# A change to a kernel

A Trainium2 kernel in Tile. Each change is traced through the code before it is run; then its result is given, and at the end why.

## The inputs

From the reference program:

~~~python
D_MODEL = 1024
BATCH = 1
SEQ = 512
DEPTH = 1
CHUNK = 64
D_MIX = D_MODEL
D_MLSTM = D_MIX // 2
N_MLSTM_HEADS = 4
DH_MLSTM = D_MLSTM // N_MLSTM_HEADS
CONV_W = 4
D_GMLP = D_MIX - D_MLSTM
N_GMLP_GROUPS = 8
DG_GMLP = D_GMLP // N_GMLP_GROUPS
GMLP_BLOCK = 128
D_IN = 4 * D_MLSTM + 2 * N_MLSTM_HEADS + 2 * D_GMLP
N_EXPERT_GROUPS = 4
EXPERTS_PER_GROUP = 8
N_EXPERTS = N_EXPERT_GROUPS * EXPERTS_PER_GROUP
TOP_K = 2
D_FF_EXPERT = 512
MOE_BLOCK = 128
EPS = 1e-6
DEPTH_2 = 2
N_MIXERS = 2
N_HGRN_LAYERS = (DEPTH_2 + 1) // 2
N_ATTN_LAYERS = DEPTH_2 // 2
HGRN_EXPAND = 128
HGRN_HEADS = D_MODEL // HGRN_EXPAND
HGRN_KEY_DIM = HGRN_EXPAND
HGRN_VAL_DIM = D_MODEL // HGRN_HEADS
HGRN_QK_WIDTH = HGRN_HEADS * HGRN_KEY_DIM
HGRN_V_WIDTH = HGRN_HEADS * HGRN_VAL_DIM
HGRN_IN_WIDTH = 2 * HGRN_QK_WIDTH + 2 * HGRN_V_WIDTH
HGRN_CHUNK = 64
ATTN_HEAD_DIM = 128
DILATED_GROUPS = ((128, 1), (512, 4), (2048, 16))
HEADS_PER_GROUP = 4
N_GROUPS = len(DILATED_GROUPS)
def setup_inputs(seed=0):
    out = dict(first_inputs(seed))
    for name, value in second_inputs(seed + 1).items():
        if name != "x":
            out[name + "_2"] = value
    return out
def setup_inputs(seed=0):
    import zlib
    import numpy as np
    out = dict(_drawn_inputs(seed))
    spreads = {}
    factors = {'b_igate': 64.0,
     'g_gmlp_v': 128.384,
     'b_spatial': 200.0,
     'b_router_group': 3.001,
     'b_router_expert': 3.042,
     'norm_mix_2': 3.174,
     'norm_ffn_2': 3.084,
     'hgrn_lb_logits_2': 2.816,
     'hgrn_out_norm_2': 4.092,
     'final_norm_2': 7.119}
    for name, (base, spread) in spreads.items():
        noise = np.random.default_rng([zlib.crc32(name.encode()), seed]).standard_normal(out[name].shape)
        drawn = base * np.exp(spread * noise) if base else spread * noise
        out[name] = __import__('jax').numpy.asarray(drawn.astype(out[name].dtype))
    for name, factor in factors.items():
        out[name] = (out[name] * factor).astype(out[name].dtype)
    return out
~~~

## The kernel

This version passes the check below. Parts that the changes do not touch are left out, as marked.

~~~python
from contextlib import ExitStack
import math
import numpy as np
import concourse.bass as bass
import concourse.tile as tile
from concourse import mybir
import concourse._compat as _compat
def _warn_once_fixed(msg, *args, **kwargs):
    pass
_compat.warn_once_per_call_stack = _warn_once_fixed
_compat.log.warn_once_per_call_stack = _warn_once_fixed
FT = mybir.dt.float32
# ... lines 13 to 19 left out
PSUM = bass.MemoryType.PSUM
# ... lines 21 to 24 left out
class Kern:
    def __init__(s, tc, a):
        s.tc, s.nc, s.a = tc, tc.nc, a
        s.slot = 0
    def after(s, later, earlier):
        s.tc.add_manual_dep(later.ins, earlier.ins.name,
                            mybir.DependencyInfo(mybir.DependencyClass.NoSync, mybir.DependencyReason.DATA),
                            reason="issue order")
    def rsqrt(s, ss, scale, n, out=None, pool=None):
# ... lines 34 to 43 left out
        for _ in range(3):
# ... lines 45 to 51 left out
    def evac_split(s, H, L, src, g=None, eng=None, then=None):
        eng = eng or s.nc.vector
        if g is None:
            return s.nc.scalar.copy(H, src), eng.tensor_sub(L, src, H.bitcast(FT))
        else:
            r = s.nc.scalar.activation(H, src, AF.Copy, scale=g)
            if then:
                s.after(r, then)
            if eng is s.nc.vector:
                eng.scalar_tensor_tensor(L, src, g, H.bitcast(FT), op0=OP.mult, op1=OP.subtract)
            else:
                s.nc.scalar.activation(src, src, AF.Copy, scale=g)
                eng.tensor_sub(L, src, H.bitcast(FT))
    def wload(s, src, parts=None, w=None):
        if w is not None:
            s.nc.sync.dma_start(w, src)
# ... lines 68 to 70 left out
        if tag is None:
            w = []
            for i, nm in enumerate(("wH", "wL")):
                t = s.whl.tile([128, 1024], FR, name=nm)
                t = t.bitcast(FT)
                w.append(t)
# ... lines 77 to 79 left out
            w = pool.tile([128, 2048], FT, name="raw", tag=tag, bufs=1)
            to = [w[:, 0:1024], w[:, 1024:2048]]
        if parts is not None:
            for i in range(2):
                parts[i].append((to[i], src[:, i * 1024:(i + 1) * 1024]))
        elif tag is None:
            for i in range(2):
                s.nc.sync.dma_start(to[i], src[:, i * 1024:(i + 1) * 1024])
        else:
            s.nc.sync.dma_start(w, src)
        return w
    def wgain(s, src):
        pool, tag = s.slots[s.slot % len(s.slots)]
        s.slot += 1
        w = pool.tile([128, 2048], FT, name="raw", tag=tag, bufs=1)
        return s.row_bcast(w[:, 0:1024], src, 1024)
# ... lines 96 to 99 left out
    def wsplit(s, w, u, g=None, eng=None, then=None):
        with s.tc.high_priority(offset=s.ahead):
            H = s.whl.tile([128, 1024], FR, name="wH", bufs=s.wbufs)
# ... lines 103 to 114 left out
    def transpose_rows(s, h, i, x, halves=(0, 4), turns=None):
        nc = s.nc
        for k in halves:
            ps = s.ps.tile([128, 4, 128], FT, name="aux")
            for kk in range(4):
                t = nc.tensor.transpose(ps[:, kk, :], h[:, i, (k + kk) * 128:(k + kk + 1) * 128], s.ident)
                if turns is not None:
                    turns.append(t)
# ... lines 123 to 125 left out
    def row_scales(s, h, rc, i, c=None, then=None, halves=False):
# ... lines 127 to 135 left out
        else:
            r = nc.scalar.activation(sq, h[:, i], AF.Square, accum_out=ss)
            if then:
                s.after(r, then)
        s.rsqrt(ss, 1.0 / 1024, 1, out=rc[:, c:c + 1])
        return r
    def finish(s, h, pool, gain, out):
# ... lines 143 to 146 left out
            r = s.small.tile([128, 1], FT, name="r1")
# ... lines 148 to 151 left out
        def store(i, o, r, then=None):
            c, rows = split[i], slice(i * 128, (i + 1) * 128)
            if c:
                t = nc.scalar.activation(o[:, :c], o[:, :c], AF.Copy, scale=r)
                if then:
                    s.after(t, then)
# ... lines 158 to 163 left out
        o2, r2, _ = scale(2)
# ... lines 165 to 167 left out
    def spread(s, rc, pool, then=None):
        ps = s.ps.tile([128, 4, 128], FT, name="aux")
        for i in range(4):
            t = s.nc.tensor.transpose(ps[:, i], rc[:, i:i + 1].to_broadcast([128, 128]), s.ident)
            if then:
                s.after(t, then)
        rb = pool.tile([128, 512], FT, name="rb")
        s.nc.scalar.copy(rb, ps.rearrange("p a b -> p (a b)"))
        return rb
    def norm_x(s, h):
        x = s.split_x()
        rc = s.small.tile([128, 4], FT, name="rc", bufs=2)
        with s.tc.high_priority(offset=400):
            for i in range(4):
                s.transpose_rows(h, i, x)
# ... lines 183 to 191 stand in the diff
        out = []
        for _ in range(4):
            o = s.pm.tile([128, 512], FT, name="mm")
            out.append(o)
        aH, aL = act
        n = len(units) * 2
        W = dict(pre or {})
        def split(ui):
            if ui not in W:
                w, u = units[ui]
                W[ui] = s.wsplit(w, u, None if g is None else g[:, 2 * ui:2 * ui + 2])
            return W[ui]
        seen = [0] * 4
        s.mms = []
        for k, j in order or [(k, j) for k in range(n) for j in range(4)]:
# ... lines 207 to 217 left out
            for p, (l, r) in enumerate(ops):
                s.mms.append(nc.tensor.matmul(out[j], l, r, start=(seen[j] == 0 and p == 0),
# ... lines 220 to 222 left out
    def add_h(s, h, i, n, o, rc=None):
        hs = h[:, i, n * 512:(n + 1) * 512]
        with s.tc.high_priority(offset=s.evac):
# ... lines 226 to 229 left out
    def out_rows(s, h, w, act, k0=0, rc=None):
# ... lines 231 to 233 left out
        for i in range(4):
            js = slice(i * 128, (i + 1) * 128)
            for n in range(2):
                o = s.pm.tile([128, 512], FT, name="mm")
# ... lines 238 to 243 left out
    def out_tiles(s, h, ws, act, rc=None):
        W = [[s.wsplit(w, u) for u in range(2)] for w in ws]
        aH, aL = act
        for i in range(4):
            js = slice(i * 128, (i + 1) * 128)
            for n in range(2):
                o = s.pm.tile([128, 512], FT, name="mm")
                for k in range(4):
                    H, L = W[n][k // 2]
                    c = slice(k % 2 * 512, k % 2 * 512 + 512)
                    for p, (l, r) in enumerate(((aH, H), (aH, L), (aL, H))):
                        s.nc.tensor.matmul(o, l[:, k, js], r[:, c], start=(k == 0 and p == 0), stop=(k == 3 and p == 2))
                s.add_h(h, i, n, o, rc)
    def out_half(s, h, n, w, act, ks, rc=None, tiles=False):
        order = [(k, i) for i in range(4) for k in range(4)] if tiles else None
        o = s.dense(unit_list([w]), act, True, ks=ks, order=order)
# ... lines 260 to 266 stand in the diff
        return s.row_bcast(t, src, n)
def mixer(s, h, later):
    nc, a, tc = s.nc, s.a, s.tc
    v = nc.vector
    cst = s.mx
    x = s.split_x()
    parts = [[], []]
    Wv = [s.wload(a["w_in"][0], parts)]
    def rows(i):
        nc.sync.dma_start(h[:, i], a["x"][i * 128:(i + 1) * 128])
    rows(0)
    for i, p in enumerate(parts):
        nc.sync.dma_start(*p[0])
    for i in range(1, 4):
        rows(i)
    Wv.append(s.wload(a["w_in"][1]))
    zero = s.wk.tile([128, 512], BF, name="zero", tag="row")
    v.memset(zero, 0.0)
    def idle(n, then=None):
        pz = s.ps.tile([128, 512], FT, name="aux")
        for i in range(n):
            t = nc.tensor.matmul(pz, zero[:, 0:128], zero, start=True, stop=True)
            if then:
                s.after(t, then)
        return t
    g1 = s.col(cst, a["norm1_g"], 8, "g1")
    rc = s.small.tile([128, 4], FT, name="rc", bufs=2)
    s.turned = idle(9)
    turns, copied, pre = [], [], {}
    for i in range(4):
        copied.append(s.transpose_rows(h, i, x, turns=turns)[0])
        if not i:
            for r in turns:
                s.after(r, s.turned)
            idle(4, turns[-1])
# ... lines 302 to 320 stand in the diff
                            channel_multiplier=-1)
    va = cst.tile([128, 4, 4, 130], FT, name="va")
    v.memset(va[:, :, :, 128:130], 1.0)
    first = [(k + kk, i) for k in (0, 4) for i in range(4) for kk in range(4)]
    o = s.dense(unit_list(Wv), x, True, g=g1, order=first, pre=pre)
    for i in range(1, 4):
        for r in turns[8 * i:8 * i + 8]:
            s.after(r, s.mms[12 * i - 7])
    for i in range(4):
        nc.scalar.activation(va[:, i, :, 0:128], o[i].rearrange("p (h d) -> p h d", h=4), AF.Copy, scale=rc[:, i:i + 1])
    rb = s.spread(rc, cst)
    qk = cst.tile([128, 8, 512], FT, name="qk")
    xp = s.wk.tile([128, 2, 515], FT, name="xpad", tag="big", bufs=2)
    v.memset(xp[:, :, 0:3], 0.0)
    for c in range(2):
        o = s.dense(unit_list([s.wload(a["w_in"][2 * c + 2 + i]) for i in range(2)]), x, False, g=g1)
        for j in range(4):
# ... lines 338 to 341 left out
            v.tensor_scalar(acc, xq[:, 3:515], cv[:, f, 3:4], None, op0=OP.mult)
            for i in range(3):
                v.scalar_tensor_tensor(acc, xq[:, i:i + 512], cv[:, f, i:i + 1], acc, op0=OP.mult, op1=OP.add)
            nc.scalar.activation(qk[:, f], acc, AF.Silu)
    later()
    wH = s.whl.tile([128, 8, 128], FR, name="wH")
    wL = s.whl.tile([128, 8, 128], FR, name="wL")
    for k in range(8):
        s.evac_split(wH[:, k], wL[:, k], wif[:, k], g1[:, k:k + 1])
    gp = s.pm.tile([128, 512], FT, name="mm")
# ... lines 352 to 356 left out
    for b, dst in ((0, ir), (1, lf)):
        v.tensor_mul(dst, gp[32 * b:32 * b + 4], rb[32 * b:32 * b + 4])
        v.tensor_scalar(dst, dst, bif[0:4, b:b + 1], None, op0=OP.add)
# ... lines 360 to 363 left out
    ab = s.wk.tile([4, 512], FT, name="row")
    v.tensor_scalar(ab, lf, 0.0, None, op0=OP.min)
    t = s.wk.tile([4, 512], FT, name="row")
    v.scalar_tensor_tensor(t, ab, 2.0, lf, op0=OP.mult, op1=OP.subtract)
    nc.scalar.activation(t, t, AF.Exp)
    nc.scalar.activation(t, t, AF.Ln, bias=1.0)
    v.tensor_sub(lf, ab, t)
    M = cst.tile([4, 512], FT, name="M")
    v.tensor_tensor_scan(M, lf, ir, 0.0, op0=OP.add, op1=OP.max)
    ones = s.wk.tile([4, 512], FT, name="row")
    v.memset(ones, 1.0)
    rowA, colB = [], cst.tile([128, 4, 4], FT, name="colB")
    pc = s.ps.tile([128, 8, 4], FT, name="aux")
    for J in range(4):
        n = 512 - 128 * J
        r = s.wk.tile([4, 512], FT, name="rowA", tag="row")[:, :n]
        v.tensor_tensor_scan(r, ones[:, :n], lf[:, 128 * J:], 0.0, op0=OP.mult, op1=OP.add)
        cb = s.wk.tile([4, 128], FT, name="cb")
        v.tensor_sub(cb, ir[:, 128 * J:128 * J + 128], r[:, 0:128])
        v.tensor_sub(r, r, M[:, 128 * J:])
# ... lines 384 to 391 stand in the diff
    nc.scalar.activation(eM, pc[:, 4:8], AF.Exp, scale=-1.0)
    z = so.rearrange("p i (h d) -> p i h d", h=4)
    nq = cst.tile([128, 4, 4], FT, name="nq")
    for hd in range(4):
        PT = []
        for J in range(4):
            n = 512 - 128 * J
            S = s.ps.tile([128, 512], FT, name="aux")
            nc.tensor.matmul(S[:, :n], qk[:, 4 + hd, 128 * J:128 * J + 128], qk[:, hd, 128 * J:], start=True, stop=True)
            R = s.ps.tile([128, 512], FT, name="aux")
            nc.tensor.matmul(R[:, :n], sel[:, hd], rowA[J], start=True, stop=True)
            E = s.wk.tile([128, 512], FT, name="t2")
            nc.scalar.activation(E[:, :n], R[:, :n], AF.Exp, bias=colB[:, J, hd:hd + 1])
            nc.gpsimd.affine_select(E[:, 0:128], E[:, 0:128], pattern=[[1, 128]], compare_op=OP.is_ge, fill=0.0,
                                    base=0, channel_multiplier=-1)
            pt = s.wk.tile([128, n], FT, name=f"pt{J}")
            v.scalar_tensor_tensor(pt, S[:, :n], 128.0 ** -0.5, E[:, :n], op0=OP.mult, op1=OP.mult)
            PT.append(pt)
        for I0 in (0, 2):
            N = s.ps.tile([128, 2, 130], FT, name="aux")
            for I in (I0, I0 + 1):
                for J in range(I + 1):
                    nc.tensor.matmul(N[:, I - I0], PT[J][:, (I - J) * 128:(I - J + 1) * 128], va[:, J, hd],
                                     start=(J == 0), stop=(J == I))
# ... lines 416 to 425 left out
    for i in range(4):
        v.scalar_tensor_tensor(vg[:, i], vg[:, i], vr[:, i:i + 1], gv, op0=OP.mult, op1=OP.mult)
# ... lines 428 to 448 left out
    def y_T(src, k0):
        for e in range(4):
            ps = s.ps.tile([128, 512], FT, name="aux")
            for i in range(4):
                nc.tensor.transpose(ps[:, i * 128:(i + 1) * 128], src[:, i, e * 128:(e + 1) * 128], s.ident)
            s.evac_split(yT[0][:, k0 + e], yT[1][:, k0 + e], ps, gy[:, k0 + e:k0 + e + 1])
# ... lines 455 to 459 left out
    for g in range(8):
        gs = slice(g * 64, (g + 1) * 64)
        mx = s.ps.tile([128, 4, 64], FT, name="aux")
        nc.tensor.matmul(mx, wsp[:, g], vg[:, :, gs], start=True, stop=True)
        v.scalar_tensor_tensor(u[:, :, gs], mx, bs[:, g:g + 1], u[:, :, gs], op0=OP.add, op1=OP.mult)
# ... lines 465 to 476 left out
def pack_mixer(I):
# ... lines 478 to 484 left out
    wif = np.zeros((128, 8, 128), np.float32)
    wif[:, :, 0:4] = w[:, 2048:2052].reshape(8, 128, 4).transpose(1, 0, 2)
    wif[:, :, 32:36] = w[:, 2052:2056].reshape(8, 128, 4).transpose(1, 0, 2)
    d["w_if"] = wif
    d["b_if"] = c(np.stack([I["b_igate"][0], I["b_fgate"][0]], 1))
    d["conv"] = c(I["conv_qk"][0].reshape(4, 8, 128).transpose(2, 1, 0))
    d["g_y"] = c(np.concatenate([I["g_mlstm_out"][0], I["g_gmlp_out"][0]]).reshape(8, 128).T)
    d["g_gmlp_v"] = I["g_gmlp_v"][0]
    d["norm1_g"] = c(I["norm1_g"][0].reshape(8, 128).T)
    d["b_sp"] = c(I["b_spatial"][0].T)
    d["w_sp"] = c(I["w_spatial"][0].transpose(2, 0, 1))
    wo = I["w_out"][0].reshape(2, 4, 128, 2, 512).transpose(0, 3, 2, 1, 4)
    d["w_out"] = c(wo.reshape(4, 128, 2048))
    e = np.zeros((36, 4, 128), np.float32)
    for i in range(4):
        e[i, i] = e[32 + i, i] = 1
# ... lines 501 to 518 stand in the diff
    nc.gpsimd.tensor_copy(order[:, 0], tab[:, 2])
    nc.gpsimd.tensor_scalar(starts, tab[:, 0, 0:32], 1.0 / 128, None, op0=OP.mult)
    for k in range(8):
        v.tensor_scalar(wr[:, k], wr[:, k], g2[:, k:k + 1], None, op0=OP.mult)
    nc.gpsimd.memset(s.sd, 0.0)
    nc.gpsimd.tensor_copy(s.sd[:, :, 1], tab[:, 1, 0:4])
    nc.gpsimd.tensor_scalar(s.sd[:, :, 5], tab[:, 1, 0:4], -1024.0, None, op0=OP.add)
    return g2, wr, brt, tab, io, order, starts
def moe(s, h, tables, early):
    nc, a, tc = s.nc, s.a, s.tc
    v = nc.vector
    mo, wk, late, sd = s.mo, s.wk, s.late, s.sd
    g2, wr, brt, tab, io, order, starts = tables
    row = tab[:, 0]
    eid, movable, twice = row[:, 32:64], tab[:, 1, 32:64], tab[:, 1, 64:96]
    strict, ones = order[:, 0], order[:, 1]
# ... lines 535 to 538 left out
        return (late if other else s.rt).tile([128, 8, 128], FT, name="xg", bufs=1)
    first = [s.pm.tile([128, 4, 128], FT, name="gu", bufs=2) for _ in range(2)]
    rc = s.small.tile([128, 4], FT, name="rc", bufs=2)
    def columns(i):
        xt = features(i == 3)
        if i == 3:
            s.row_scales(h, rc, i)
        pt = []
        for k in (0, 4):
            ps = s.ps.tile([128, 4, 128], FT, name="aux")
            for kk in range(4):
                pt.append(nc.tensor.transpose(ps[:, kk, :], h[:, i, (k + kk) * 128:(k + kk + 1) * 128], s.ident))
            if k and i == 3:
                v.tensor_copy(xt[:, 4:8], ps)
            else:
                nc.scalar.copy(xt[:, k:k + 4], ps)
# ... lines 555 to 561 stand in the diff
    def in_order(*groups):
        for g, n in zip(groups, groups[1:]):
            for m in n:
                s.after(m, g[-1])
    lg, pen, l1 = T("lg", 4, 36), T("pen", 4, 4), T("l1", 4, 32)
    A = T("A", 4, 32, dt=BF)
    E = T("E", 2, 4, 32)
    gm, m1, m2, sm = T("gm", 4), T("m1", 4), T("m2", 4), T("sm", 3, 4)
    gl = lg[:, :, 0:4]
    def choose(i, pl):
        c = slice(i, i + 1)
        def maximum(x, powers, m, e, f):
            v.tensor_reduce(m[:, c], x, axis=AX.X, op=OP.max)
            v.scalar_tensor_tensor(e, x, m[:, c], powers, op0=OP.is_equal, op1=OP.mult, accum_out=sm[:, f, c])
        def first(out, e, f, op):
            v.tensor_scalar(out, e, 2.0, sm[:, f, c], op0=OP.mult, op1=op)
        l, p = l1[:, i], pen[:, i]
        v.scalar_tensor_tensor(lg[:, i], pl, rc[:, c], brt, op0=OP.mult, op1=OP.add)
        maximum(gl[:, i], row[:, 96:100], gm, p, 0)
        first(p, p, 0, OP.is_le)
        v.scalar_tensor_tensor(l.rearrange("p (g e) -> p g e", g=4), p[:, :, None].to_broadcast([128, 4, 8]), -1e30,
                               lg[:, i, 4:36].rearrange("p (g e) -> p g e", g=4), op0=OP.mult, op1=OP.add)
        for r, m in enumerate((m1, m2)):
            e = E[:, r, i]
            maximum(l, row[:, 64:96], m, e, 1 + r)
            first(e, e, 1 + r, OP.is_gt)
            if r == 0:
                v.scalar_tensor_tensor(l, e, -2e30, l, op0=OP.mult, op1=OP.add)
        return v.tensor_add(A[:, i], E[:, 0, i], E[:, 1, i])
    eg, pg, d, q = T("eg", 4, 4), T("pg", 4), T("d", 4), T("q", 4)
    def weigh(then, ranked):
        s.after(v.tensor_tensor(eg, gl, gm[:, :, None].to_broadcast([128, 4, 4]), op=OP.subtract), then)
        s.after(nc.scalar.activation(eg, eg, AF.Exp), ranked)
        s.after(v.tensor_sub(d, m2, m1), then)
        s.after(nc.scalar.activation(d, d, AF.Exp), ranked)
        s.after(nc.scalar.copy(sd[:, :, 0], rc), ranked)
        def rest(then):
            first = wk.tile([128, 4, 32], FT, name="first", tag="pq", bufs=1)
            v.tensor_tensor(first, E[:, 0], eid[:, None, :].to_broadcast([128, 4, 32]), op=OP.mult)
            v.tensor_reduce(sd[:, :, 2], first, axis=AX.X, op=OP.add)
            s.after(v.tensor_reduce(pg, eg, axis=AX.X, op=OP.add), then)
# ... lines 603 to 608 left out
    slot, sq = T("slot", 2, 4), T("sq", 5, 2, 4)
# ... lines 610 to 613 left out
        return wk.tile([128, 4, 128], FT, name="oh", bufs=2)
    oh = onehots()
    def place(i):
        p = s.pm.tile([128, 2, 32], FT, name="dn", bufs=4)
        for j in range(i + 1):
            t = nc.tensor.matmul(p[:, 0], strict if j == i else ones, A[:, j], start=(j == 0), stop=(j == i))
            s.after(t, s.turned)
        if i == 3:
            for j in range(4):
                nc.tensor.matmul(p[:, 1], ones, A[:, j], start=(j == 0), stop=(j == 3))
        c = nc.scalar.copy(rank[:, i], p[:, 0])
        if i == 3:
            c = nc.scalar.copy(rank[:, 4], p[:, 1])
        for e in range(2):
            r = v.scalar_tensor_tensor(oh[:, i, 64 * e:64 * e + 64], io[:, 0:64], rank[:, i, e:e + 1],
                                       A[:, i, e:e + 1].to_broadcast([128, 64]), op0=OP.is_equal, op1=OP.mult)
        return r, c
    def side_of(oh, then=None):
        ps = s.pm.tile([128, 16], FT, name="dn", bufs=4)
        for i in range(4):
            s.turned = nc.tensor.matmul(ps, oh[:, i], sd[:, i], start=(i == 0), stop=(i == 3))
            if then:
                s.after(s.turned, then)
        k = wk.tile([128, 16], FT, name="kept", bufs=3)
        nc.scalar.copy(k, ps)
# ... lines 639 to 647 left out
    def in_pair(p):
        return at_slots(sq[:, p // 4], io[:, 128 * (p % 4):128 * (p % 4) + 128], 128)
    def prepare(p, oh, then):
        side = side_of(oh, then)
        at = wk.tile([128, 1], I32, name="at", bufs=2)
        v.tensor_scalar(at, side[:, 5:6], 1024.0, None, op0=OP.add)
        nc.gpsimd.indirect_dma_start(xs[p % 2], None, s.rows, bass.IndirectOffsetOnAxis(ap=at, axis=0),
                                     bounds_check=511, oob_is_err=False)
        return side
    def pick(i):
        for k in range(8):
            t = nc.tensor.matmul(first[k // 4][:, k % 4], h[:, i, k * 128:(k + 1) * 128], oh[:, i],
                                 start=(i == 0 and k % 4 == 0), stop=(i == 3), skip_group_check=True)
            s.after(t, s.turned)
        s.turned = t
    out = s.mms
    pls, pt, mm = [], [], []
    for i in range(4):
        nc.gpsimd.dma_start(s.rows[i * 128:(i + 1) * 128], h[:, i])
        xt, t = columns(i)
        pt.append(t)
        p, t = logits(i, xt)
        pls.append(p)
        mm.append(t)
# ... lines 672 to 682 stand in the diff
        key, e0, hit, fl = T("key", 32), T("e0", 1), T("hit", 32), T("fl", 1)
        r = v.scalar_tensor_tensor(key, cn, float(CAP), eid, op0=OP.is_gt, op1=OP.mult)
        s.after(r, last)
        v.tensor_reduce(e0, key, axis=AX.X, op=OP.max)
        v.scalar_tensor_tensor(hit, eid, e0, movable, op0=OP.is_equal, op1=OP.mult, accum_out=fl)
        mv, by = T("mv", 32), T("by", 1)
        v.tensor_scalar(by, e0, -1.0, float(TWICE), op0=OP.mult, op1=OP.add)
        v.scalar_tensor_tensor(mv, twice, fl, hit, op0=OP.mult, op1=OP.subtract)
        v.tensor_scalar(mv, mv, by, -1.0, op0=OP.mult, op1=OP.mult)
        v.tensor_add(mv, eid, mv)
        nb, oe, ob = T("nb", 32), T("oe", 32), T("ob", 32)
        past = wk.tile([128, 32, 512 // CAP - 1], FT, name="past", tag="pq", bufs=1)
        v.tensor_tensor(past, cn[:, :, None].to_broadcast([128, 32, 512 // CAP - 1]),
                        row[:, None, 1:512 // CAP].to_broadcast([128, 32, 512 // CAP - 1]), op=OP.is_gt)
        v.tensor_reduce(nb, past, axis=AX.X, op=OP.add)
        v.tensor_sub(nb, nb, hit)
        v.tensor_tensor_scan(oe, io[:, 1:2].to_broadcast([128, 32]), nb, 0.0, op0=OP.mult, op1=OP.add)
# ... lines 700 to 716 left out
        q = wk.tile([128, 2, 4, 32], FT, name="pq", tag="pq", bufs=1)
# ... lines 718 to 720 left out
        last = v.tensor_tensor(sq, f[:, None].to_broadcast([128, 5, 2, 4]),
                               tab[:, 1, 100:105, None, None].to_broadcast([128, 5, 2, 4]), op=OP.subtract)
        s.after(v.tensor_scalar(slot, f, -float(NE * CAP), None, op0=OP.add), last)
        ei = T("ei", NB + 1 + NE, p=1, dt=I32)
        r = v.tensor_copy(ei[:, NB + 1:], mv[0:1])
        s.after(r, last)
        s.after(v.tensor_copy(ei[:, NB:NB + 1], oe[0:1, 31:32]), last)
# ... lines 728 to 730 left out
        s.after(v.tensor_copy(pairs[0:64], m2_[0:64, :, 0]), last)
        s.after(v.tensor_copy(pairs[64:128], m2_[64:128, :, 1]), last)
        def blocks(then):
# ... lines 734 to 736 left out
            s.after(v.tensor_tensor(b1, ob[:, None, :].to_broadcast([128, NB, 32]), bb, op=OP.is_le), then)
            s.after(v.tensor_tensor(b2, oe[:, None, :].to_broadcast([128, NB, 32]), bb, op=OP.is_gt), then)
# ... lines 739 to 751 left out
    def turn(x, side, e, odd, between):
        xg = features(odd)
        for k in (0, 4):
            ps = s.ps.tile([128, 4, 128], FT, name="aux")
            then = s.turned
            for kk in range(4):
                s.turned = nc.tensor.transpose(ps[:, kk], x[:, (k + kk) * 128:(k + kk + 1) * 128], s.ident)
                s.after(s.turned, then)
# ... lines 760 to 764 left out
    def prepare_over(oh, then=None):
        side = side_of(oh, then)
        at = wk.tile([128, 1], I32, name="at", bufs=2)
        v.scalar_tensor_tensor(at, side[:, 5:6], 2.0, tab[:, 1, 110:111], op0=OP.mult, op1=OP.add)
        x = wk.tile([128, 512], FT, name="xo", tag="pq", bufs=1)
        nc.gpsimd.memset(x, 0.0)
        nc.gpsimd.indirect_dma_start(x, None, s.rows.rearrange("t (b n) -> (t b) n", b=2),
                                     bass.IndirectOffsetOnAxis(ap=at, axis=0), bounds_check=1023, oob_is_err=False)
        return x, side
    def over_slots(sl):
        return at_slots(sl, io[:, 0:CAP], CAP)
    def turn_over(x, side, e):
        xg = features(False)
        ps = s.ps.tile([128, 4, 128], FT, name="aux")
        then = s.turned
        for k in range(4):
            s.turned = nc.tensor.transpose(ps[:, k], x[:, k * 128:(k + 1) * 128], s.ident)
            s.after(s.turned, then)
# ... lines 783 to 785 left out
    def hidden(pg_, pu, ax, m, between=None):
# ... lines 787 to 790 left out
        pt = s.ps.tile([128, 4, 128], FT, name="aux")
        for f in range(4):
            s.turned = nc.tensor.transpose(pt[:, f, :m], sg[:m, f * 128:(f + 1) * 128], s.ident[:m, :m])
            if last:
                s.after(s.turned, last)
        hT = late.tile([128, 4, 128], FT, name="hT", bufs=1)
        nc.scalar.copy(hT[:, :, :m], pt[:, :, :m])
        ot = late.tile([128, 512], FR, name="ot", bufs=2)
        v.tensor_scalar(ot[:m], io[:m], ax[:m, 1:2], None, op0=OP.is_equal)
# ... lines 800 to 805 left out
    def scatter(n, y, ot, m, then=None, add_then=None):
        for i in range(4):
            pc = s.pm.tile([128, 512], FT, name="dn", bufs=4)
            for k, r in enumerate(y):
                t = nc.tensor.matmul(pc, ot[:m, i * 128:(i + 1) * 128], r[:m], start=(k == 0), stop=(k == 1))
                if then:
                    s.after(t, then)
            s.add_h(h, i, n, pc)
            if add_then:
                s.after(s.added, add_then)
# ... lines 816 to 823 left out
    def gate_up():
        return [s.pm.tile([128, 512], FT, name="gu", bufs=2) for _ in range(2)]
    def mlp(cur, W, extra, then, midway):
# ... lines 827 to 830 left out
        for w in range(2):
            for k in range(8):
                for b, ww in enumerate(W):
                    t = nc.tensor.matmul(gu[w][64 * b:64 * b + 64], xg[:, k, 64 * b:64 * b + 64],
                                         s.part(ww[w][k // 4], k % 4), start=(k == 0), stop=(k == 7))
                    if not k and s.done:
                        s.after(t, s.done)
# ... lines 838 to 843 left out
        mid = flush(1, s.turned)
        y = []
        for n in range(2):
            pd = s.pm.tile([128, 512], FT, name="dn", bufs=4)
            for f in range(4):
                for b, ww in enumerate(W):
                    m = nc.tensor.matmul(pd[64 * b:64 * b + 64], hT[:, f, 64 * b:64 * b + 64], s.part(ww[2][n], f),
                                         start=(f == 0), stop=(f == 3))
                    if not n and not f:
                        s.after(m, mid)
            y.append(weighted(pd, ax, 128))
        s.done = m
        if start:
            s.turned = m
            r = then()
            s.done = s.turned
# ... lines 860 to 863 left out
    def fold_pair(inner):
        if inner:
            return [late.tile([64, 512], FT, name="fold", tag="ot", bufs=2) for _ in range(2)]
        return [s.junk.tile([64, 512], FT, name="fold", tag="junk"), wk.tile([64, 512], FT, name="fold", tag="pq", bufs=1)]
    def fold(ps, t):
        nc.scalar.copy(t, ps[64:128])
        v.tensor_add(t, ps[0:64], t)
        return t
    def half_sums(xg, part, w, t):
        ps = s.pm.tile([128, 512], FT, name="dn", bufs=4)
# ... lines 874 to 878 left out
    def rest(gu, ax, part, inner=False):
        hT, ot = hidden(*gu, ax, CAP, flush)
        room = fold_pair(inner)
        for n in range(2):
            pd = s.pm.tile([128, 512], FT, name="dn", bufs=4)
# ... lines 884 to 888 left out
    def loads(E2):
        W = [([None] * 2, [None] * 2, [None] * 2) for _ in range(2)]
        def load(w, hf, b, e):
            src = a[("w_gate", "w_up", "w_down")[w]][bass.ds(e, 1), hf].rearrange("a p n -> p (a n)")
            W[b][w][hf] = s.wload(src)
        return W, [lambda w=w, hf=hf, b=b, e=e: load(w, hf, b, e)
                   for w in range(3) for hf in range(2) for b, e in enumerate(E2)]
    def overflow_block(it):
# ... lines 897 to 903 left out
        e = nc.values_load(ei[0:1, bass.ds(it, 1)], engines=(ET.SP,), min_val=0, max_val=NE - 1,
# ... lines 905 to 907 left out
        def part(w, hf, k):
            t = late.tile([128, 512], FR, name="piece", tag=("yH", "yL")[len(pieces) % 2], bufs=2)
            t = t.bitcast(FT)
            pieces.append(t)
            src = a[("w_gate", "w_up", "w_down")[w]][bass.ds(e, 1), hf].rearrange("a p n -> p (a n)")
            nc.sync.dma_start(t, src[:, k * 512:(k + 1) * 512])
# ... lines 914 to 928 left out
    with tc.high_priority(offset=400):
        for k, ps in enumerate(first):
            gains(xg, 4 * k, ps, 128)
    ei, ef, places, pairs, blocks, last = slots(placed)
# ... lines 933 to 935 left out
    cur = [xg, None]
    oh, oh0 = in_pair(1), oh
    side = None
    extra = nx = xo = s.done = None
    for p in range(16):
        if p == 15:
            s.slots, s.slot = s.slots[:-len(s.own)], s.slot % len(s.slots)
        E2 = nx
        if p < 15:
            nx = [expert(NB + 3 + 2 * p + b) for b in range(2)] if p else (2, 3)
        if p == 1:
            W = W1
            for l in ls[ahead:]:
                l()
        elif p:
# ... lines 951 to 957 stand in the diff
                overflow_block(it)
        over = 2 * p + 2 == TWICE
        if over:
            oh = over_slots(sq[:, 4])
        elif 0 < p < 14:
            oh = in_pair(p + 2)
        def then():
            if p == 15:
                return None, None
            r = turn(xs[(p + 1) % 2], side, pairs[:, p + 1:p + 2], p % 2 == 0,
                     lambda: prepare(p + 2, oh if p else in_pair(2), s.turned) if p < 14 else None)
            return r, turn_over(*xo, places[0:CAP, TWICE:TWICE + 1]) if over else None
        def midway(w, k, t):
            nonlocal side, oh, xo
            if p == 0 and (w, k) == (0, 3):
# ... lines 973 to 986 left out
def pack_moe(I):
# ... lines 988 to 992 left out
    d["w_rt"] = c(np.concatenate([I["w_router_group"][0], I["w_router_expert"][0]], 1).reshape(8, 128, 36).transpose(1, 0, 2))
    d["b_rt"] = np.concatenate([I["b_router_group"][0], I["b_router_expert"][0]])
# ... lines 995 to 1005 left out
    t[:, 1, 64 + TWICE] = 1
    t[:, 2] = np.triu(np.ones((128, 128)), 1)
    d["moe_tab"] = t
    d["iota512"] = np.tile(np.arange(512, dtype=np.float32), (128, 1))
# ... lines 1010 to 1048 left out
def between(s, h, gbc):
    x = s.split_x()
    first = None
    with s.tc.high_priority(offset=400):
# ... lines 1053 to 1058 left out
    r1 = s.small.tile([128, 4], FT, name="rc", bufs=2)
    r2 = s.small.tile([128, 4], FT, name="rc", bufs=2)
    for i in range(4):
        s.row_scales(h, r1, i, then=first)
# ... lines 1063 to 1067 left out
def hgrn(s, h, gain, x, rc):
    nc, v, a = s.nc, s.nc.vector, s.a
    cst, wk, hp = s.hc, s.wk, s.hp
    lt = cst.tile([128, 3, 8], FT, name="lt")
    nc.scalar.dma_start(lt, a["lb"])
    lm = cst.tile([128, 8], FT, name="lm")
    s.after(v.tensor_tensor(lm, lt[:, 0], lt[:, 1], op=OP.max), s.xdone)
    v.tensor_tensor(lm, lm, lt[:, 2], op=OP.max)
    v.tensor_sub(lt, lt, lm[:, None, :].to_broadcast([128, 3, 8]))
    nc.scalar.activation(lt, lt, AF.Exp)
    ls = cst.tile([128, 8], FT, name="ls")
    v.tensor_add(ls, lt[:, 1], lt[:, 2])
    oml = cst.tile([128, 8], FT, name="oml")
    v.tensor_add(lm, ls, lt[:, 0])
    v.reciprocal(lm, lm)
    lb = cst.tile([128, 8], FT, name="lb")
    v.tensor_mul(lb, lt[:, 0], lm)
# ... lines 1085 to 1094 left out
    for i in range(4):
        t = cst.tile([128, 4, 128], FT, name=f"pair{i}")
        nc.gpsimd.memset(t[64:128, :, 0:64], 0.0)
        pairs.append(t)
    def load(c):
        return [s.wload(a["hgrn_w"][2 * c + i]) for i in range(2)]
    def features(u):
# ... lines 1102 to 1108 left out
        if Y:
            yT.append(finish(Y.pop()))
        hd = []
        for j in range(2):
            col = slice(2 * u + j, 2 * u + j + 1)
            b = hp.tile([128, 512], FT, name="b", bufs=4)
            with s.tc.high_priority(offset=s.evac):
# ... lines 1116 to 1120 left out
            hd.append([None, kt, None, b])
        for j in range(2):
            q = hp.tile([128, 512], FT, name="qs", bufs=4)
            with s.tc.high_priority(offset=s.evac):
# ... lines 1125 to 1127 left out
        for j in range(2):
            col = slice(2 * u + j, 2 * u + j + 1)
            q, kt, _, b = hd[j]
# ... lines 1131 to 1147 left out
    def scores(q, k, ck, b):
# ... lines 1149 to 1156 left out
        ps = s.ps.tile([128, 4, 64], FT, name="aux")
        products(ps, k, q)
        v.tensor_mul(A, ps, dg[:, None, :].to_broadcast([128, 4, 64]))
        for lv, w in enumerate((1, 2, 4, 8, 16, 32, 64)):
# ... lines 1161 to 1169 left out
            ps = s.ps.tile([128, 4, 64], FT, name="aux")
            if w == 32:
# ... lines 1172 to 1176 left out
                for p in range(2):
                    rows = slice(64 * p, 64 * p + 32)
                    nc.scalar.copy(A[rows, :, 32:64], ps[rows, :, 32:64])
# ... lines 1180 to 1182 left out
            else:
# ... lines 1184 to 1186 left out
                nc.scalar.copy(P[0:64, :, 64:128], ps[0:64])
                nc.scalar.copy(P[0:64, :, 0:64], A[0:64])
                nc.scalar.copy(P[64:128, :, 64:128], A[64:128])
# ... lines 1190 to 1203 left out
        for p0 in (0, 3):
            ps = s.ps.tile([128, 3, 128], FT, name="aux")
# ... lines 1206 to 1208 left out
            nc.scalar.copy(C[:, p0:p0 + 3], ps)
        return P, C
    blocks = {1: ((0, 0),), 2: ((1, 1), (0, 3)), 3: ((2, 2), (1, 4), (0, 5))}
    def read(j, ABC, vt, gs, ss):
        P, C = ABC
        hs = slice(j * 128, (j + 1) * 128)
        po = s.ps.tile([128, 4, 128], FT, name="aux")
        for I in range(4):
            cross = blocks.get(I, ())
            for n, (J, p) in enumerate(cross):
                nc.tensor.matmul(po[:, I], C[:, p], vt[:, J, hs], start=(n == 0), stop=False)
# ... lines 1220 to 1226 left out
    def finish(Y):
        yT = hp.tile([128, 2, 512], FR, name="hyH", bufs=2), hp.tile([128, 2, 512], FR, name="hyL", bufs=2)
        for j in range(2):
            ps = s.ps.tile([128, 4, 128], FT, name="aux")
            for i in range(4):
                nc.tensor.transpose(ps[:, i], Y[j][:, i], s.ident)
# ... lines 1233 to 1237 left out
    for u in range(4):
        hd = features(u)
        S = [scores(*hd[j]) for j in range(2)]
# ... lines 1241 to 1244 left out
        Y.append([read(j, S[j], vt, gs, ss) for j in range(2)])
# ... lines 1246 to 1250 left out
def attn(s, h, gain, x, rc):
    nc, v, a = s.nc, s.nc.vector, s.a
    cst, wk, hp = s.hc, s.wk, s.hp
# ... lines 1254 to 1264 left out
    pt = s.ps.tile([128, 4, 128], FT, name="aux")
    for r in range(4):
        nc.tensor.transpose(pt[:, r], rb.rearrange("p (u r) -> p r u", r=4)[:, r], s.ident)
    v.tensor_copy(rp, pt[:, :, 0])
    def rope(ps, dst):
        t = wk.tile([128, 512], FT, name="t2", bufs=s.t2)
        nc.scalar.copy(t[0:64], ps[64:128])
        nc.scalar.copy(t[64:128], ps[0:64])
# ... lines 1273 to 1278 left out
    def weigh(g, j, q, k):
        nk = 2 if g == 0 else 1
        S = wk.tile([128, 4, nk, 128], FT, name="S", tag="big" if g == 0 else "t2", bufs=2 if g == 0 else s.t2)
        if g == 0:
            for n0 in (0, 2):
                ps = s.ps.tile([128, 2, 2, 128], FT, name="aux")
# ... lines 1285 to 1293 left out
        else:
            ps = s.ps.tile([128, 4, 128], FT, name="aux")
# ... lines 1296 to 1313 left out
    def turn(g, j, S):
        nk = 2 if g == 0 else 1
        for e in range(nk):
            ps = s.ps.tile([128, 4, 128], FT, name="aux")
            n0 = 1 if (nk == 2 and e == 0) else 0
            for n in range(n0, 4):
                nc.tensor.transpose(ps[:, n], S[:, n, e], s.ident)
            t = hp.tile([128, 4, 128], FT, name="PT", tag="s2", bufs=s.s2)
            nc.scalar.copy(t[:, n0:], ps[:, n0:])
            PT[g, j, e] = t
    for g in range(3):
        qk = []
        for kind in range(2):
            i0 = (kind * 3 + g) * 2
            o = s.dense(unit_list([s.wload(a["attn_w"][i0 + i]) for i in range(2)]), x, False, g=gain)
            for j in range(4):
                t = hp.tile([128, 512], FT, name="qk", tag="s2", bufs=s.s2)
                with s.tc.high_priority(offset=100):
                    rope(o[j], t)
                qk.append(t)
        last = None
        for j in range(5):
            S = weigh(g, j, qk[j], qk[4 + j]) if j < 4 else None
            if j > 0:
                turn(g, j - 1, last)
            last = S
    rows = {}
    for st, src in (("m", mx), ("l", ls)):
        for g in range(3):
            ps = s.ps.tile([128, 512], FT, name="aux")
            for n in range(4):
                nc.tensor.transpose(ps[0:4, n * 128:(n + 1) * 128], src[:, g, n], s.ident)
            t = hp.tile([4, 512], FT, name="row", tag="s2", bufs=s.s2)
            if g == 0:
                nc.scalar.copy(t, ps[0:4])
            else:
                nc.scalar.copy(t.rearrange("p (u r) -> p r u", r=4), ps[0:4].rearrange("p (r u) -> p r u", r=4))
            rows[st, g] = t
    M = hp.tile([4, 512], FT, name="rowM", tag="s2", bufs=s.s2)
    v.tensor_tensor(M, rows["m", 0], rows["m", 1], op=OP.max)
    v.tensor_tensor(M, M, rows["m", 2], op=OP.max)
    for g in range(3):
        v.tensor_sub(rows["m", g], rows["m", g], M)
        nc.scalar.activation(rows["m", g], rows["m", g], AF.Exp, scale=sc)
        v.tensor_mul(rows["l", g], rows["l", g], rows["m", g])
    v.tensor_add(M, rows["l", 0], rows["l", 1])
    v.tensor_add(M, M, rows["l", 2])
    v.reciprocal(M, M)
    for g in range(3):
        v.tensor_mul(rows["m", g], rows["m", g], M)
        t = hp.tile([36, 512], FR, name="row", tag="s2", bufs=s.s2)
# ... lines 1365 to 1368 left out
    for g in range(3):
# ... lines 1370 to 1373 left out
        for i in range(4):
            t = hp.tile([128, 512], FT, name="vt", tag="s2", bufs=s.s2)
            nc.scalar.activation(t, o[i], AF.Copy, scale=(rc if g == 0 else rp)[:, i:i + 1])
            vt.append(t)
        V.append(vt)
    for g in range(3):
# ... lines 1380 to 1385 left out
        for j in range(4):
            pb = s.ps.tile([128, 512], FT, name="aux")
            nc.tensor.matmul(pb, sel[:, j], rows["w", g], start=True, stop=True)
            bc = wk.tile([128, 512], FT, name="t2", bufs=s.t2)
            nc.scalar.copy(bc, pb)
            po = s.ps.tile([128, 4, 128], FT, name="aux")
# ... lines 1392 to 1407 left out
def pack_blk2(I):
# ... lines 1409 to 1422 left out
    for l in range(2):
        w, wd = I["ffn_w_in_2"][l], I["ffn_w_down_2"][l]
        ps = []
        for q in range(5):
            ps += [half(w[:, 512 * q:512 * q + 512]), half(w[:, 2816 + 512 * q:2816 + 512 * q + 512])]
        ps.append(half(np.concatenate([w[:, 2560:2816], w[:, 5376:5632]], 1)))
        d[f"ffn_w{l}"] = np.concatenate(ps)
        ps = [out(wd[512 * q:512 * q + 512]) for q in range(5)]
        ps.append(rows(wd[2560:]))
        d[f"ffn_d{l}"] = np.concatenate(ps)
    d["norms"] = c(np.stack([I["norm_mix_2"][0], I["norm_ffn_2"][0], I["norm_mix_2"][1], I["norm_ffn_2"][1], I["final_g"]])
# ... lines 1434 to 1449 left out
    ang = (inv[:, None] * pos[None]).astype(np.float32)
    r = np.zeros((128, 2, 512), np.float32)
    r[:64, 0] = r[64:, 0] = np.cos(ang)
    r[:64, 1] = -np.sin(ang)
    r[64:, 1] = np.sin(ang)
    d["rope"] = r
    qi, ki = np.arange(128)[:, None], np.arange(128)[None]
    am = np.full((128, 4, 128), -1e30, np.float32)
    am[:, 0][ki >= qi] = 0
    am[:, 1][ki <= qi] = 0
    am[:, 2][(ki <= qi) & ((qi - ki) % 4 == 0)] = 0
    d["attn_mask"] = am
    return d
def build(tc, a, out):
    s, nc = Kern(tc, a), tc.nc
# ... lines 1465 to 1470 stand in the diff
            return c.enter_context(tc.tile_pool(name=name, bufs=bufs, reuse_waits="tile", **kw))
        cst = pool(top, "cst")
        s.small = pool(top, "small", 3)
        s.junk = pool(top, "junk")
        raw = pool(top, "raw")
        own = [(raw, f"r{i}") for i in range(3)]
        s.whl = pool(top, "whl", 3)
        h = cst.tile([128, 4, 1024], FT, name="h")
        s.sd = cst.tile([128, 4, 16], FT, name="sd")
        dram = pool(top, "dram", space=bass.MemoryType.DRAM)
        s.rows = dram.tile([512, 1024], FT, name="rows")
        s.ident = cst.tile([128, 128], FT, name="ident")
# ... lines 1483 to 1489 stand in the diff
            s.rt = pool(c1, "rt")
            with ExitStack() as c:
                s.slots = own
                s.xp, s.wk, s.mx = pool(c, "xp1"), pool(c, "wk1", 2), pool(c, "mx")
# ... lines 1494 to 1499 stand in the diff
                s.own = own
                s.slots = s.spare + [None] * 3 + own
                s.slot = 0
                s.late, s.mo, s.wk = pool(c, "late", 2), pool(c, "mo"), pool(c, "wk2", 2)
                s.pm, s.ps = pool(c, "pm2", space=PSUM), pool(c, "ps2", 2, space=PSUM)
                def early():
                    s.slots, s.slot = own, 0
                    parts = [[], []]
                    s.first = [s.wload(a["hgrn_w"][0], parts)]
                    for p in parts:
                        nc.sync.dma_start(*p[0])
                    s.first.append(s.wload(a["hgrn_w"][1]))
                    s.gbc = s.wgain(a["final_g"])
                    s.pre = {}
                    presplit(0)
                def presplit(i, then=None):
                    s.ahead = 0
                    s.pre[i] = s.wsplit(*unit_list(s.first)[i], gn[:, 0, 2 * i:2 * i + 2], None if i else nc.gpsimd, then)
# ... lines 1518 to 1520 left out
        s.slots = own
        s.slot = 0
        with ExitStack() as c:
            s.xp = pool(c, "xp3")
            s.pm, s.ps = pool(c, "pm3", 5, space=PSUM), pool(c, "ps3", 3, space=PSUM)
            s.t2, s.s2 = 5, 28
            for l, mixing in enumerate((hgrn, attn)):
                with ExitStack() as cc:
                    s.hp, s.hc, s.wk = pool(cc, f"hp{l}"), pool(cc, f"hc{l}"), pool(cc, f"wk{l}", 2)
                    x, rc = between(s, h, s.gbc) if l == 0 else s.norm_x(h)
                    mixing(s, h, gn[:, 2 * l], x, rc)
                with ExitStack() as cc:
                    s.hp = pool(cc, f"hf{l}")
                    if l == 1:
                        gs = pool(cc, "fn")
                        gbc = s.bcast(gs, a["final_norm"], 1024, bufs=1)
                    ffn(s, h, gn[:, 2 * l + 1], a[f"ffn_w{l}"], a[f"ffn_d{l}"])
                    if l == 1:
                        with tc.high_priority(offset=400):
                            s.finish(h, gs, gbc, out)
def pack(inputs):
    I = {k: np.asarray(v) for k, v in inputs.items()}
    d = {"x": np.ascontiguousarray(I["x"][0]), "ident": np.eye(128, dtype=np.float32)}
# ... lines 1544 to 1561 left out
~~~

## The check

Each version is built for the chip and then run in the instruction-level simulator with its race detector on. The run must end, and the outputs must be finite and agree with the reference within bounds. A version can fail by a data race, a semaphore race, a deadlock, NaN or inf, wrong values, a read of memory that it has not written, or a refusal by the build. The simulator fills memory that was never written with NaN and refuses most reads of bytes that still belong to an earlier tile. Tile gives a tile its slot at its first write; tiles of one tag take their slots in the order in which the code first writes them, while other ready work may be reordered; a deadlock over slots is found when the kernel is built. The race detector takes semaphore waits and drains, with what follows from them, as order. Queue order serves between TensorE's matmuls and transposes, except in the row-tile case below; on another engine it does not order a compute instruction's write after an earlier compute instruction's read, whatever the distance. It also counts as data races, when nothing orders them, two engines on one PSUM bank and 32-partition quadrant, reads included; two matmuls from different row tiles of one tiling mode into one bank and quadrant; and two Pool instructions in which different Q7 cores both read or both write the same 16 partitions, the cores being counted from each operand's start partition. A wait on an engine's compute instruction covers its earlier compute instructions. Most reads of SBUF or PSUM bytes last written under another tensor's name are refused, padding included.

## Change 1, to the kernel above

~~~diff
--- before.py
+++ after.py
@@ -183,9 +183,13 @@
         for i in range(4):
             s.row_scales(h, rc, i)
         return x, rc
+    def table(s, t, src):
+        t = s.nc.scalar.dma_start(t, src)
+        if s.hold:
+            s.after(t, s.hold)
     def col(s, pool, src, n, name):
         t = pool.tile([128, n], FT, name=name)
-        s.nc.scalar.dma_start(t, src)
+        s.table(t, src)
         return t
     def dense(s, units, act, token_major, ks=None, blocks=False, g=None, order=None, pre=None):
         nc = s.nc
@@ -260,7 +264,7 @@
         for i in range(4):
             s.add_h(h, i, n, o[i], rc)
     def row_bcast(s, t, src, n):
-        s.nc.scalar.dma_start(t, bass.AP(tensor=src.tensor, offset=src.offset, ap=[[0, 128], [1, n]]))
+        s.table(t, bass.AP(tensor=src.tensor, offset=src.offset, ap=[[0, 128], [1, n]]))
         return t
     def bcast(s, pool, src, n, tag="big", bufs=3):
         t = pool.tile([128, n], FT, name="bc", tag=tag, bufs=bufs)
@@ -302,19 +306,20 @@
             pre = {u: s.wsplit(Wv[0], u, g1[:, 2 * u:2 * u + 2], None, copied[0] if u else None) for u in range(2)}
     for i in range(4):
         s.row_scales(h, rc, i, then=copied[i])
+    s.hold = copied[3]
     cv = cst.tile([128, 8, 4], FT, name="cv")
-    nc.scalar.dma_start(cv, a["conv"])
+    s.table(cv, a["conv"])
     wif = s.wk.tile([128, 8, 128], FT, name="wif", tag="big", bufs=2)
-    s.after(nc.scalar.dma_start(wif, a["w_if"]), copied[3])
+    s.table(wif, a["w_if"])
     bif = cst.tile([4, 2], FT, name="bif")
-    nc.scalar.dma_start(bif, a["b_if"])
+    s.table(bif, a["b_if"])
+    gv = s.bcast(cst, a["g_gmlp_v"], 512, "gv", 1)
     gy = cst.tile([128, 8], FT, name="gy")
-    nc.scalar.dma_start(gy, a["g_y"])
+    s.table(gy, a["g_y"])
     bs = cst.tile([128, 8], FT, name="bs")
-    nc.scalar.dma_start(bs, a["b_sp"])
+    s.table(bs, a["b_sp"])
     wsp = cst.tile([128, 8, 128], FT, name="wsp")
-    s.after(nc.scalar.dma_start(wsp, a["w_sp"]), copied[3])
-    gv = s.bcast(cst, a["g_gmlp_v"], 512, "gv", 1)
+    s.table(wsp, a["w_sp"])
     sel = cst.tile([36, 4, 128], FR, name="sel")
     nc.gpsimd.dma_start(sel, a["sel36"])
     nc.gpsimd.affine_select(wsp, wsp, pattern=[[0, 8], [1, 128]], compare_op=OP.is_ge, fill=0.0, base=0,
@@ -384,8 +389,14 @@
         rs = cst.tile([36, n], FR, name=f"rowA{J}")
         nc.gpsimd.memset(rs.bitcast(FT), 0.0)
         s.evac_split(rs[0:4], rs[32:36], r)
-        nc.tensor.transpose(pc[:, J, :], cb, s.ident[0:4, 0:4])
-        nc.tensor.transpose(pc[:, 4 + J, :], M[:, 128 * J:128 * J + 128], s.ident[0:4, 0:4])
+        turn = nc.tensor.transpose(pc[:, J, :], cb, s.ident[0:4, 0:4])
+        if J == 1:
+            fill = s.ps.tile([128, 512], FT, name="aux")
+            for _ in range(6):
+                r = nc.tensor.matmul(fill, x[0][:, 0, 0:128], x[0][:, 0], start=True, stop=True)
+                s.after(r, turned)
+            s.after(turn, r)
+        turned = nc.tensor.transpose(pc[:, 4 + J, :], M[:, 128 * J:128 * J + 128], s.ident[0:4, 0:4])
         rowA.append(rs)
     v.tensor_copy(colB, pc[:, 0:4])
     eM = cst.tile([128, 4, 4], FT, name="eM")
@@ -501,18 +512,18 @@
     d["sel36"] = e
     return d
 NE, CAP, NB = 32, 64, 16
-TWICE = 22
+TWICE = 14
 def moe_tables(s):
     nc, a, v, rt = s.nc, s.a, s.nc.vector, s.rt
     g2 = s.col(rt, a["norm2_g"], 8, "g2")
     wr = rt.tile([128, 8, 36], FT, name="wr")
-    nc.scalar.dma_start(wr, a["w_rt"])
+    s.table(wr, a["w_rt"])
     brt = rt.tile([128, 36], FT, name="brt")
-    nc.scalar.dma_start(brt, bass.AP(tensor=a["b_rt"].tensor, offset=a["b_rt"].offset, ap=[[0, 128], [1, 36]]))
+    s.table(brt, bass.AP(tensor=a["b_rt"].tensor, offset=a["b_rt"].offset, ap=[[0, 128], [1, 36]]))
     tab = rt.tile([128, 3, 128], FT, name="tab")
-    nc.scalar.dma_start(tab, a["moe_tab"])
+    s.table(tab, a["moe_tab"])
     io = rt.tile([128, 512], FT, name="io")
-    nc.scalar.dma_start(io, a["iota512"])
+    s.table(io, a["iota512"])
     order = rt.tile([128, 2, 128], BF, name="order")
     starts = rt.tile([128, 32], BF, name="starts")
     nc.gpsimd.memset(order[:, 1], 1.0)
@@ -555,7 +566,14 @@
         return xt, pt
     def logits(i, xt):
         pl = s.ps.tile([128, 36], FT, name="aux") if i < 2 else s.pm.tile([128, 36], FT, name="dn", bufs=4)
-        mm = [nc.tensor.matmul(pl, xt[:, k], wr[:, k], start=(k == 0), stop=(k == 7)) for k in range(8)]
+        if i == 2:
+            lt = s.pm.tile([36, 128], FT, name="dn", bufs=4)
+            mm = [nc.tensor.matmul(lt, wr[:, k], xt[:, k], start=(k == 0), stop=(k == 7)) for k in range(8)]
+            lc = wk.tile([36, 128], FT, name="lc", tag="pq", bufs=1)
+            nc.scalar.copy(lc, lt)
+            mm.append(nc.tensor.transpose(pl, lc, s.ident[0:36, 0:36]))
+        else:
+            mm = [nc.tensor.matmul(pl, xt[:, k], wr[:, k], start=(k == 0), stop=(k == 7)) for k in range(8)]
         if i < 3:
             s.row_scales(h, rc, i)
         return pl, mm
@@ -672,11 +690,15 @@
     in_order(out[:24], pt[0], out[24:36], mm[0], pt[1][:4], out[36:42], pt[1][4:], out[42:], mm[1], pt[2], pt[3], mm[2], mm[3])
     s.turned = mm[3][-1]
     choose(0, pls[0])
-    for i in range(4):
-        placed, ranked = place(i)
-        if i < 3:
-            choose(i + 1, pls[i + 1])
+    choose(1, pls[1])
+    choose(2, pls[2])
+    for i in (0, 2):
+        place(i)
+        placed, ranked = place(i + 1)
+        if not i:
+            choose(3, pls[3])
         pick(i)
+        pick(i + 1)
     weigh_rest = weigh(placed, ranked)
     def slots(last):
         cn = rank[:, 4]
@@ -951,7 +973,7 @@
             W, l_ = loads(E2)
             for l in l_:
                 l()
-        if p == 15:
+        if p == 13:
             flush()
             nrem = nc.values_load(ei[0:1, NB:NB + 1], min_val=0, max_val=NB - 1, skip_runtime_bounds_check_because=why)
             with tc.For_i(0, nrem, 1) as it:
@@ -1465,6 +1487,7 @@
     s.ahead = 300
     s.logits_first = 400
     s.evac = 100
+    s.hold = None
     s.wbufs = 3
     with ExitStack() as top:
         def pool(c, name, bufs=1, **kw):
@@ -1483,7 +1506,7 @@
         nc.scalar.dma_start(s.ident, a["ident"])
         gn = cst.tile([128, 5, 8], FT, name="gn")
         def tables():
-            nc.scalar.dma_start(gn, a["norms"])
+            s.table(gn, a["norms"])
             nc.vector.tensor_mul(gn[:, 0], gn[:, 0], gn[:, 4])
             return moe_tables(s)
         with ExitStack() as c1:
@@ -1494,6 +1517,7 @@
                 s.pm, s.ps = pool(c, "pm1", 5, space=PSUM), pool(c, "ps1", 3, space=PSUM)
                 rt = []
                 mixer(s, h, lambda: rt.append(tables()))
+                s.hold = None
             with ExitStack() as c:
                 more = pool(c, "raw2", side="right")
                 s.spare = [(more, f"m{i}") for i in range(11)]
~~~

### Trace

1. Hunks in diff order.
 - `table`: an ACT-queue DMA plus an optional NoSync edge to `s.hold`; `col` and `row_bcast` go through it.
 - Mixer tables: `s.hold = copied[3]`; `gv` moves before `gy`.
 - Row loop: at `J == 1`, six matmuls into a new "aux" tile `fill`, ordered between transposes of `pc`.
 - `TWICE` 22 to 14; `moe_tables` loads through `table`.
 - `logits(2)`: transposed product into `lt` ("dn"), copy to `lc` ("pq"), transpose into `pl`.
 - Choose/place/pick regrouped in pairs.
 - The overflow loop moves from `p == 15` to `p == 13`.
 - `s.hold` is None at build start and after the mixer; `gn` loads through `table`.

2. `table`. It rebinds its own local `t` to the DMA instruction; `col` keeps its own `t` and still returns the tile, as does `row_bcast`. Is `s.hold` set before the first call? `s.hold = None` stands in `build` ahead of the pools, and `g1` is loaded in the mixer later, so the attribute exists. `wgain` returns what `row_bcast` returns, still the tile.

3. Can the edge form a cycle? `copied[3]` is the evacuation of row 3's transposes. It needs `h`, `s.ident` and aux slots, and row 3's transposes are also ordered behind a matmul of the first `dense` (`s.mms`). `s.ident` is loaded by a plain `dma_start`; `g1`, used by the presplits, is loaded before the hold. None of the held tables (`cv`, `wif`, `bif`, `gv`, `gy`, `bs`, `wsp`, `gn`, the MoE tables) feeds `copied[3]`. The old code already put the same edge on `wif` and `w_sp`. Data order is still Tile's: `affine_select(wsp, ...)` follows `s.table(wsp, ...)` in the code. `gv` has a tag of its own, "gv" with one buffer, so its move changes no rotation. No cycle.

4. `fill`. At J=0 `turned` is set by the second transpose; at J=1 it is read. J=2 and 3 skip the branch. The name `r` is overwritten by a matmul, but `evac_split(rs[0:4], rs[32:36], r)` comes before, and the next trip rebinds `r`. Operands: `x[0][:, 0, 0:128]` is a [128,128] stationary, `x[0][:, 0]` a [128,512] moving operand, output 512 fp32, one bank. Both come from the split x that `dense` multiplies, so it is written; `dense` has read it. Slots: ps1 has 3 "aux"; `pc` holds one from J=0, `fill` takes another and is released after its last matmul, having no reader. Does `start=True` disturb `pc`? The Trainium skill's PSUM page says the clear covers the bank written, and two live tiles do not share one. PE-only writes whose stationary operands all start at partition 0, as those of the fills and of the transposes into `pc` do, are served by queue order. The edges run turned(0), six fills, turn(1): acyclic.

5. `logits(2)`. `wr[:, k]` is [128,36] stationary, `xt[:, k]` [128,128] moving, giving 36x128, which is `lt`'s shape. `lc` [36,128] is written whole by ACT from PSUM, then transposed with the 36x36 identity into [128,36], `pl`'s shape, fp32 to fp32. Every element that `choose(2)` reads is written, and the result is the same logits. `mm` now has nine entries; `in_order` takes whole groups and `g[-1]`, the transpose, precedes mm[3]. That transpose waits for the ACT copy, which waits for the eight matmuls: forward only.

6. Slots of "dn" (4) in first-write order: `lt`, `pl2`, `pl3`, then the place tiles p0, p1, p2, p3. p0 takes the fourth. p1 can take `lt`'s, freed by the `lc` copy. p2 can take `pl2`'s, freed by `choose(2)`, which stands before any place. p3 can take `pl3`'s, freed by `choose(3)`, called before `place(2)`. Further releases come from the rank copies. "aux" (2): `pl0` and `pl1` are freed by choose 0 and 1, which need only rc and tables; the later transposes of rows 2 and 3 rotate as before. "pq", one buffer: `lc` dies at the transpose, before `past` and the others are written. No wait points backward.

7. Regrouping. Trip i=0: place(0) uses A[:,0], place(1) A[:,0..1]; choices 0 to 2 are already done. Then choose(3), pick(0), pick(1). Trip i=2: place(2), place(3), pick(2), pick(3). Does any pick read `oh[:, i]` unwritten? Each place(i) writes both halves of `oh[:, i]` first. `rank[:, 4]` is written in place(3). `placed, ranked` end as place(3)'s. pick's `start` remains at i==0 and k%4==0, so each bank of `first` is cleared once and 0,1,2,3 order holds. `s.turned` edges chain PE forward.

8. `TWICE`. `by = 14 - e0`; `mv` gives position 14 the value e0 and position e0 the value 14: still a swap, identity when e0 = 14. `over = 2*p+2 == TWICE` now holds at p=6 (was 10), and pair 7 holds places 14 and 15 as pair 11 held 22 and 23. Parity is even both times, so `turn` uses `features(True)` (late) while `turn_over` takes `features(False)` (rt): no tile clash. `places[:, TWICE]` and the flag at `64 + TWICE` follow the constant. Position 14 lies beyond the static first pairs (0,1) and (2,3). How `movable` and the overflow columns are packed is left out.

9. Weight slots: 12 per pair over 11+3+3 = 17. Pair 7 starts elsewhere in the rotation than pair 11, but `s.part` handles both kinds of slot at every pair. No fault shows.

10. Loop at p=13. Is live state overwritten? Block 13's xg came from `turn` at p=12 with odd True, in late, just as block 15's did; `rt`'s xg is free for the loop body. `flush()` empties the pending work as at 15. New across the loop: `side` for pair 14 in "kept" (3 buffers), `xs[0]` filled by `prepare(14)`, and `nx` registers for pair 14. `oh` is reassigned by `in_pair(15)` after the loop. One "kept" for a body's `side_of` still fits beside `side`; `prepare_over` uses "pq", not `xs`. The body's remaining lines are left out. `TWICE`'s result adds to `h`, and `s.rows` was copied earlier, so expert inputs do not depend on when the overflow adds land. `mlp(13)` meets the same empty flush state that `mlp(15)` met. The slot trim at p=15 is independent of the loop.

11. No fault follows from printed lines. The riskiest new access is the overflow body running while pair 14's gather and `side` are live; the parity argument `p % 2 == 0` in `turn` and the three "kept" buffers close the printed part. The forecast is a pass, with residual risk in the unseen loop body and table packing.

Verdict before the run: it passes the check (chance of passing: 77 in 100).

### Result

The version passed the check.

## Why change 1 passed

A near version deadlocked:

~~~text
DeadlockException: Deadlock detected!
Tile row_920 (needed by I-921, InstTensorScalarPtr from kernel.py::372) is waiting for a slot of tag 'row' (without tag= or offset=, a tile's tag is its name) of pool 'wk1' (bufs=2); all of that tag's slots are held by row_918, zero_107.
Tile raw_2262 (needed by I-2263, InstDMACopy from kernel.py::89) is waiting for a slot of tag 'r1' of pool 'raw' (bufs=1); all of that tag's slots are held by raw_1681.
Tile raw_2264 (needed by I-2265, InstDMACopy from kernel.py::89) is waiting for a slot of tag 'r2' of pool 'raw' (bufs=1); all of that tag's slots are held by raw_1775.
[cut]
~~~

From that version to this one:

~~~diff
--- before.py
+++ after.py
@@ -392,5 +392,9 @@
         turn = nc.tensor.transpose(pc[:, J, :], cb, s.ident[0:4, 0:4])
         if J == 1:
-            s.after(turn, idle(7, turned))
+            fill = s.ps.tile([128, 512], FT, name="aux")
+            for _ in range(6):
+                r = nc.tensor.matmul(fill, x[0][:, 0, 0:128], x[0][:, 0], start=True, stop=True)
+                s.after(r, turned)
+            s.after(turn, r)
         turned = nc.tensor.transpose(pc[:, 4 + J, :], M[:, 128 * J:128 * J + 128], s.ident[0:4, 0:4])
         rowA.append(rs)
~~~

The easiest place to break was the source of the filler matmuls at `J == 1`. They now read `x[0][:, 0, 0:128]` and `x[0][:, 0]`, a tile of the mixer's split input, for which no second `s.split_x()` is printed in the mixer, and they write a fresh "aux" tile. In the printed lines `zero` is therefore last read by `idle(4, turns[-1])`, and its slot comes free early.

The near version called `idle(7, turned)`, whose matmuls read `zero`, a tile with `tag="row"` in a pool of 2 buffers. `zero` then had to stay live until J=1. Before that, `ab` and `t` each need a "row" slot. The message shows it: `row_920` waits while `row_918` and `zero_107` hold both slots; by the printed line numbers, line 372 of the near version is `v.scalar_tensor_tensor(t, ab, 2.0, lf, ...)`, so `row_920` is `t` and `row_918`, numbered just before it, is `ab`, whose last read also needs `t`. The cycle closes through data and through the order edge that puts `idle` after `turned`. `t` makes `lf`, `lf` makes `M` by a scan, `turned` at J=0 is the transpose that reads `M`, and `idle` must come after `turned`. The waits on `r1` and `r2` of pool `raw` are likely downstream.

The rules are the stated one, that tiles of one tag share its buffers and take slots in first-write order, and the message's list of holders.

On a chip. No chip run of this version is shown, and a pass in the simulator leaves that open.

The trace in hindsight. The forecast was right, but the decisive risk was only half closed. Step 4 decided this place: it verified that `x[0]` is written, counted the "aux" slots and found the edges acyclic. It did not ask how long the fillers keep their source tile live, nor count the two "row" slots, which is where the near version stopped. Recounted: 12 of 17 weight slots, p=6 against 10 for the over pair, and the "dn" order all agree with the printed code. Steps 8, 9 and 10 rested partly on left-out lines (table packing, `s.part`, the loop body); the pass settles those doubts for the simulator only as far as these inputs run those lines.

To carry over. When filler work is added late in a kernel, check which tile it reads: a late read holds that tile's slot, and if later tiles of the same tag must be written before the filler can run, and the tag's other slots do not suffice for them, the build deadlocks.
